# A change to a kernel

A Trainium2 kernel in raw Bass. Each change is traced through the code before it is run; then its result is given, and at the end why.

## The inputs

From the reference program:

~~~python
D_MODEL = 4096
BATCH = 1
SEQ = 256
DEPTH = 1
DEC_BATCH = 8
DEC_SEQ = 8
PAST_LEN = 2048
PAGE_SIZE = 128
W_A = D_MODEL // 4
W_B = D_MODEL // 2
W_C = D_MODEL // 4
MIX = W_A + W_B + W_C
CONV_A = 3
CONV_B = 4
LRU_HEADS = 16
LRU_HD = W_B // LRU_HEADS
LRU_C = 8.0
S5_GROUP = 16
S5_G = W_C // S5_GROUP
S5_P = 64
EPS = 1e-6
SPLITS = (W_A, W_A, W_A, W_A, W_B, W_B, W_C, W_C)
IN_COLS = 4 * W_A + 2 * W_B + 2 * W_C
kernel_name = "hybrid_conv_rglru_s5_decoder_step"
~~~

The reference program's inputs, by name, type and shape:

~~~text
x_prompt: float32 [1, 256, 4096]
x_sample: float32 [8, 8, 4096]
c_prompt: float32 [1, 4096]
c_sample: float32 [8, 4096]
state_conv_a: float32 [1, 8, 2, 1024]
state_conv_b: float32 [1, 8, 3, 2048]
state_lru_h: float32 [1, 8, 2048]
state_s5_re: float32 [1, 8, 64, 64]
state_s5_im: float32 [1, 8, 64, 64]
g_norm: float32 [1, 4096]
w_ada: float32 [1, 4096, 12288]
b_ada: float32 [1, 12288]
w_in: float32 [1, 4096, 10240]
w_conv_a: float32 [1, 3, 1024]
b_conv_a: float32 [1, 1024]
w_conv_b: float32 [1, 4, 2048]
b_conv_b: float32 [1, 2048]
w_rg: float32 [1, 16, 128, 128]
b_rg: float32 [1, 16, 128]
w_ig: float32 [1, 16, 128, 128]
b_ig: float32 [1, 16, 128]
lru_lambda: float32 [1, 2048]
s5_lambda_re: float32 [1, 64, 64]
s5_lambda_im: float32 [1, 64, 64]
s5_log_dt: float32 [1, 64]
s5_b_re: float32 [1, 64, 64, 16]
s5_b_im: float32 [1, 64, 64, 16]
s5_c_re: float32 [1, 64, 16, 64]
s5_c_im: float32 [1, 64, 16, 64]
s5_d: float32 [1, 64, 16]
w_glu: float32 [1, 1024, 1024]
b_glu: float32 [1, 1024]
w_out: float32 [1, 4096, 4096]
g_final: float32 [4096]
~~~

## The kernel

This version passes the check below. Parts that the changes do not touch are left out, as marked.

~~~python
from contextlib import ExitStack
import concourse.bass as bass
import numpy as np
from concourse import mybir
F32 = mybir.dt.float32
F32R = mybir.dt.float32r
ALU = mybir.AluOpType
ACT = mybir.ActivationFunctionType
P = 128
D = 4096
KT = D // P
TP, DB, DS = 256, 8, 8
T = TP + DB * DS
W_A, W_B, W_C = D // 4, D // 2, D // 4
S5_P, S5_I = 64, 16
EPS = 1e-6
COLS = 512
SLAB = 2 * COLS
BLK = COLS // P
# ... lines 20 to 34 stand in the diff
XW = PB - 3
C_BADA, C_G, C_WCA, C_BCA, C_WCB, C_BCB = 0, 96, 128, 152, 160, 224
# ... lines 37 to 48 left out
        self.sem, self.base, self.local = sem, 0, 0
# ... lines 50 to 55 left out
    def enter(self, i, per):
        self.start, self.per = self.now(), per
        self.base, self.local = self.start + i * per, 0
    def leave(self, n):
        assert self.local == self.per, (self.sem.name, self.local, self.per)
        self.base, self.local = self.start + n * self.per, 0
def build(nc, a):
    ctx = ExitStack()
    with ctx:
        def sem(name):
            return ctx.enter_context(nc.semaphore(name))
        ORIGIN, WORDS = 16512, 53208
        def at(name, off, *shape, dt=F32):
            n = int(np.prod(shape))
            assert off + n <= WORDS, name
            t = nc.alloc_sbuf_tensor_at(name, [P, *shape], dt, offset=ORIGIN + 4 * off)
            return t
# ... lines 73 to 78 left out
        NC_ = 8 * SW
        o_act = take(NC_ + 24 * T)
# ... lines 81 to 83 left out
        X = at("x", o_act, KT, T)
        ACTS = at("acts", o_act, NC_ + 24 * T)
        H_HI = at("h_hi", o_h, KT, T, dt=F32R)
        H_LO = at("h_lo", o_h + KT * T, KT, T, dt=F32R)
        RAW = at("w_raw", o_raw, RING, SLAB)
# ... lines 89 to 94 stand in the diff
        SEL, ONES = SELONES[:, 0:9], SELONES[:, 9:9 + P]
        o_s5h0 = take(512)
# ... lines 97 to 117 left out
        MASK = at("s5_mask", s + 2560, SW)
        STEP = at("s5_step", s + 2888, SW)
# ... lines 120 to 125 stand in the diff
        HRI = at("s5_h", s + 4200, 2, SW)
        o_b = o_act + NC_ + 8 * T
        o_s5 = o_b + NC_
        SG = at("silu_c", o_b, 8, SW)
# ... lines 130 to 138 left out
        Y_HI = at("y_hi", s, 8, SW, dt=F32R)
        Y_LO = at("y_lo", s + NC_, 8, SW, dt=F32R)
        ZG = at("z_glu", o_pad, BLK, SW)
        WG = at("w_gates", s, BLK, 2, P)
        PADB = at("pad_b", s + 1024, BLK, PB)
        SGB = at("silu_b", s + 1024, BLK, T)
        XB = at("xb", s + 2416, BLK, XW)
        R = at("lru_r", s + 3792, 2, XW)
        IG = at("lru_i", s + 4480, 2, XW)
        AA = at("lru_a", s + 5168, 2, XW)
        TH = at("lru_t", s + 5856, 2, XW)
# ... lines 150 to 155 left out
        CST = ACTS[:, 0:NC_].rearrange("p (n w) -> p n w", w=SW)
        CSTS = CST[:, :, TP:SW].rearrange("p n (s w) -> p n s w", w=DS + 1)
# ... lines 158 to 160 left out
        BROWS = BROW[:, :, TP:T].rearrange("p n (s w) -> p n s w", w=DS)
        SGS = SG[:, :, TP:SW].rearrange("p n (s w) -> p n s w", w=DS + 1)
        PADAS = PADA[:, :, 2 + TP:PA].rearrange("p n (s w) -> p n s w", w=DS + 2)
        PADBS = PADB[:, :, 3 + TP:PB].rearrange("p n (s w) -> p n s w", w=DS + 3)
        XS = X[:, :, TP:T].rearrange("p n (s w) -> p n s w", w=DS)
        HTS = HT[:, :, TP:T].rearrange("p n (s w) -> p n s w", w=DS)
# ... lines 167 to 176 stand in the diff
            sem, ["w_hi_done", "w_lo_done", "slab_done", "bank_done", "bank_free"])
        sq_done, sqa_done, sum_done, root_done, rstd_done = map(
# ... lines 179 to 191 stand in the diff
                  "hs_out", "lru_staged"])
        out_b, bg_done, convb_staged = sem("out_b"), sem("bg_done"), sem("convb_staged")
        mix_hi_done, mix_lo_done, x_back, gacc_done, gacc_out, gsel_done, gmod_done = map(
            sem, ["mix_hi_done", "mix_lo_done", "x_back", "gacc_done", "gacc_out", "gsel_done", "gmod_done"])
        y_done2, ysq_done, ysum_done, yroot, rstd2_done, fin_dve, fin_pool, out_y = map(
            sem, ["res_done", "ysq_done", "ysum_done", "yroot", "rstd2_done", "fin_dve", "fin_pool", "out_y"])
        ysq_used, lru_act, staged_a, c_done, fin_act = map(sem, ["ysq_used", "lru_act", "staged_a", "c_done", "fin_act"])
# ... lines 199 to 206 left out
        def _(sp):
            for one in from_one:
# ... lines 209 to 221 stand in the diff
            sp.wait_ge(bg_done, 4 + 1)
            sp.wait_ge(lru_staged, 8 + 1)
            sp.wait_ge(convb_staged, 4)
            for n in range(RING):
                sp.dma_start(ADA2[:, n], a["ada"][2 * ADA_J * SPG + n]).then_inc(gate_landed[n], 16)
            with sp.Fori(0, N_O * SPG // RING - 1) as r:
                for n in range(RING):
# ... lines 229 to 231 left out
                    sp.dma_start(ADA2[:, n], a["ada"][2 * ADA_J * SPG + (r + 1) * RING + n]).then_inc(
                        gate_landed[n], 16)
            for g in range(FIN_DVE):
                sp.wait_ge(fin_dve, g + 1)
                sp.dma_start(a["y"][g], X[:, 4 * g:4 * g + 4]).then_inc(out_y, 16)
            for g in range(FIN_DVE, ADA_J):
# ... lines 238 to 264 stand in the diff
            pe.wait_ge(sqa_done, 8)
# ... lines 266 to 297 stand in the diff
                            pe.wait_ge(bbu_ready, u + 1)
                        pe.wait_ge(bu_used, 4 * u + j + 1)
                        r = slice(32 * j, 32 * j + 32)
                        mm(A0[0][:, 0:SW], BBU[r, 0, :], UU[r, :], start=True, stop=True)
                        mm(A0[1][:, 0:SW], BBU[r, 1, :], UU[r, :], start=True, stop=True).then_inc(bu_done, 1)
                    if c in (6, 9, 12, 15):
# ... lines 304 to 309 left out
                        mm(A0[2][r, 0:SW], CC[:, 0, j, :], HRI[:, 0, :], start=True, stop=False)
                        mm(A0[2][r, 0:SW], CC[:, 1, j, :], HRI[:, 1, :], start=False, stop=True).then_inc(y_done, 1)
# ... lines 312 to 323 stand in the diff
                            pe.wait_ge(xb_ready, 2 * i + pr + 1)
                            pe.wait_ge(gates_used, 2 * i + pr + 1)
                            for hd in range(2):
                                for w in range(2):
                                    last = mm(A0[2 * w + hd][:, 0:XW], WG[:, 2 * pr + hd, w, :],
                                              XB[:, 2 * pr + hd, :], start=True, stop=True)
                            last.then_inc(gates_done, 1)
            per = [2] * 4 + [1] * 8 + [0] * 4
            with pe.Fori(0, N_O) as j:
                n = 0
# ... lines 334 to 340 stand in the diff
                            k = 2 * n + kk
                            r = 32 * (k % 4)
                            last = mm(A0[0][r:r + 32, :], CT[:, k, :], ADA2[:, n % RING, kk, :], start=k < 4,
                                      stop=k >= KT - 4)
                        last.then_inc(gate_used, 1)
                        n += 1
                    if c == 13:
                        pe.wait_ge(gacc_out, j + 1)
                        pe.wait_ge(gmod_done, j + 1)
                        for b in range(BLK):
                            last = mm(A0[1][:, 9 * b:9 * b + 9], ACC2[:, b * P:(b + 1) * P], SEL, start=True,
# ... lines 352 to 356 left out
        def _(act):
# ... lines 358 to 362 left out
            def hi(nb, c, first=False):
                act.wait_ge(w_landed[c % RING], 4 * nb + 16 * (c // RING + 1))
                if not first:
                    act.wait_ge(slab_done, nb + c + 1 - RING + 1)
                fn(W_HI[:, c % RING], RAW[:, c % RING].rearrange("p (k n) -> p k n", k=2), ACT.Copy).then_inc(
                    w_hi_done, 1)
            def bank_ready(q, b, nb_next):
                if b < BLK - 1:
                    act.wait_ge(bank_done, 3 * q + b + 1)
                else:
                    act.wait_ge(slab_done, nb_next + 1)
# ... lines 374 to 393 left out
            fn(T0[2][:], T0[2][:], ACT.Exp).then_inc(s5_act, 1)
            act.wait_ge(s5_dve, 2)
            fn(T0[6][:], T0[6][:], ACT.Exp).then_inc(s5_act, 1)
            act.wait_ge(small_in, 16 * 7)
            act.wait_ge(s5_dve, 3)
            fn(NEG8SP[:], NEG8SP[:], ACT.Exp).then_inc(s5_act, 1)
# ... lines 400 to 434 stand in the diff
                then(fn(TCOS[par][:], TCOS[par][:], ACT.Square))
                fn(TCOS[par][:], TCOS[par][:], ACT.Copy, scale=-2.0, bias=1.0)
                fn(TSIN[par][:], TSIN[par][:], ACT.Sin, scale=TWO_PI).then_inc(table_done, 1)
            tables(0, 0)
            with act.Fori(0, 2) as h:
                st.enter(h, 32)
# ... lines 441 to 447 stand in the diff
                            act.wait_ge(bu_done, 4 * u + 1)
                            fn(UU[:], CST[:, u, :], ACT.Copy)
                            fn(BBU[:], BB[:, u], ACT.Copy).then_inc(bbu_ready, 1)
                        if c == 5:
                            act.wait_ge(cc_in, 16 * (u + 1))
                            fn(CC[:, 1], CC[:, 1], ACT.Copy, scale=-1.0).then_inc(cc_ready, 1)
# ... lines 454 to 487 left out
            for c in range(AHEAD, AHEAD + 2 * SPGG):
                hi(SLAB_G, c)
                if c in (6, 10):
                    g = (c - 6) // 4
                    for b in range(BLK):
                        if b == 0 and g == 0:
# ... lines 494 to 500 stand in the diff
            def rows_out(i, pr):
                act.wait_ge(hs_done, 2 * i + pr + 1)
                for hd in range(2):
                    n = 4 * i + 2 * pr + hd
                    fn(BROW[:, n, 0:TP], R[:, hd, 0:TP], ACT.Copy)
                    last = fn(BROWS[:, n], R[:, hd, TP:XW].rearrange("p (s w) -> p s w", w=DS + 3)[:, :, 3:], ACT.Copy)
# ... lines 507 to 515 stand in the diff
                            act.wait_ge(gates_done, 2 * i + pr + 1 + 1)
                            act.wait_ge(hs_out, 2 * i + pr + 1)
                            act.wait_ge(lru_staged, 2 * i + pr + 1)
                            for w, buf, col in ((0, R, C_BRG), (1, IG, C_BIG)):
                                for hd in range(2):
                                    last = fn(buf[:, hd, :], A0[2 * w + hd][:, 0:XW], ACT.Sigmoid,
# ... lines 522 to 524 left out
                            for hd in range(2):
                                n8 = NEG8SP[:, bass.ds(4 * i + 2 * pr + hd, 1)]
                                fn(AA[:, hd, :], R[:, hd, :], ACT.Exp, scale=n8)
                                last = fn(TH[:, hd, :], R[:, hd, :], ACT.Tanh, scale=n8)
                            last.then_inc(lru_act, 1)
                            act.wait_ge(lru_act, 4 * i + 2 * pr + 1)
                            fn(R[:], AA[:], ACT.Square).then_inc(lru_act, 1)
                        if g == 1 and c in (12, 17):
                            pr = c // 17
                            act.wait_ge(root_in, 2 * i + pr + 1)
# ... lines 535 to 552 stand in the diff
                if i == 4:
# ... lines 554 to 556 left out
                dst = H_HI[:, 4 * i:4 * i + 4, :]
# ... lines 558 to 564 left out
            def group_o(j, last_group):
                nb = SLAB_O + j * SPG
                for c in range(AHEAD, SPG if last_group else AHEAD + SPG):
                    hi(nb, c)
                    if c == 15:
                        act.wait_ge(gate_used, 16 * (j + 1))
                        fn(ACC2[:], A0[0][:], ACT.Copy).then_inc(gacc_out, 1)
# ... lines 572 to 578 stand in the diff
                    act.wait_ge(ysq_used, 4 * j + max(b - 1, 0) + 1)
                    fn(SQO[:, b % 2, :], X[:, 4 * j + b, :], ACT.Square).then_inc(ysq_done, 1)
            with act.Fori(0, N_O - 1) as j:
# ... lines 582 to 585 left out
            for g in range(FIN_DVE, ADA_J):
                for b in range(BLK):
                    k = 4 * g + b
                    act.wait_ge(fin_pool, k - 4 * FIN_DVE + 1)
                    last = fn(X[:, k, :], X[:, k, :], ACT.Copy, scale=PAR[:, C_GF + k:C_GF + k + 1])
                last.then_inc(fin_act, 1)
        @block.vector
        def _(dve):
            tt, ts, stt = nc.vector.tensor_tensor, nc.vector.tensor_scalar, nc.vector.scalar_tensor_tensor
            st = dve_step
            MUL, ADD, SUB = ALU.mult, ALU.add, ALU.subtract
# ... lines 597 to 599 left out
            def lo(nb, c):
                dve.wait_ge(w_hi_done, nb + c + 1)
                tt(W_LO[:, c % RING], RAW[:, c % RING].rearrange("p (k n) -> p k n", k=2),
                   W_HI[:, c % RING].bitcast(F32), SUB).then_inc(w_lo_done, 1)
# ... lines 604 to 672 left out
            then(tt(MAG[:, w], FI[:, w], B_RE[:, w], MUL))
# ... lines 674 to 681 stand in the diff
                dve.wait_ge(h_hi_done, j + 1)
# ... lines 683 to 688 stand in the diff
                for kk in range(BLK):
                    ts(HT[:, kk, 0:TP], HT[:, kk, 0:TP], MOD[:, 1, kk, 0:1], MOD[:, 0, kk, 0:1], MUL, ADD)
                then(tt(HTS[:], HTS[:], MOD[:, 1, :, 1:9].unsqueeze(3).to_broadcast([P, BLK, DB, DS]), MUL))
                tt(HTS[:], HTS[:], MOD[:, 0, :, 1:9].unsqueeze(3).to_broadcast([P, BLK, DB, DS]), ADD).then_inc(
                    ht_done, 1)
# ... lines 694 to 705 stand in the diff
                qr, qi = Q[par][:, 0, :], Q[par][:, 1, :]
                bu_re, bu_im = A0[0][:, 0:SW], A0[1][:, 0:SW]
# ... lines 708 to 716 left out
                then(nc.vector.tensor_copy(Q[par][:, :, TP:SW:DS + 1], S5H0[:, t, :, :]))
                dve.wait_ge(coef_done, t + 1)
                nc.vector.tensor_tensor_scan(qr, COEF[:], qr, 0.0, MUL, ADD)
# ... lines 720 to 726 stand in the diff
                then(ts(AROWS[:, n], PADAS[:, b, :, 0:DS], col(C_WCA + n), col(C_BCA + n), MUL, ADD))
                for k in (1, 2):
                    stt(AROW[:, n, 0:TP], PADA[:, b, k:k + TP], col(C_WCA + 8 * k + n), AROW[:, n, 0:TP], MUL, ADD)
# ... lines 730 to 736 left out
            with dve.Fori(0, 2) as h:
                st.enter(h, 16 * 4 + 4 * 4 - 1)
                dve.wait_ge(pada_ready, h + 1)
                for m in range(4):
                    u = 4 * h + m
                    nb = SLAB_A + u * SPG
                    for c in range(AHEAD, AHEAD + SPG):
# ... lines 744 to 746 left out
                        if m == 2 and c in (5, 8, 11, 14):
# ... lines 748 to 759 stand in the diff
                    stt(CST[:, u, :], CST[:, u, :], col(C_S5D + u), A0[2][:, 0:SW], MUL, ADD).then_inc(y_sum, 1)
            st.leave(2)
            for i in range(4):
                dve.wait_ge(y_hi_done, i + 1)
                tt(Y_LO[:, 2 * i:2 * i + 2, :], CST[:, 2 * i:2 * i + 2, :], Y_HI[:, 2 * i:2 * i + 2, :].bitcast(F32),
                   SUB).then_inc(y_lo_done, 1)
            for c in range(AHEAD, AHEAD + 2 * SPGG):
# ... lines 767 to 773 stand in the diff
            def conv_b(i, hd):
                n = 4 * i + hd
                ins = ts(XB[:, hd, :], PADB[:, hd, 0:XW], col(C_WCB + n), col(C_BCB + n), MUL, ADD)
# ... lines 777 to 780 left out
            def lru(i, pr):
# ... lines 782 to 787 left out
                for hd in range(2):
                    last = nc.vector.tensor_tensor_scan(R[:, hd, :], AA[:, hd, :], TH[:, hd, :], 0.0, MUL, ADD)
                last.then_inc(hs_done, 1)
# ... lines 791 to 804 stand in the diff
                            pr = c // 17
                            dve.wait_ge(lru_act, 4 * i + 2 * pr + 2)
# ... lines 807 to 815 stand in the diff
            for i in range(8):
                dve.wait_ge(mix_hi_done, i + 1)
                dst, hi_ = H_LO[:, 4 * i:4 * i + 4, :], H_HI[:, 4 * i:4 * i + 4, :].bitcast(F32)
# ... lines 819 to 826 left out
            def group_o(j, last_group):
                for c in range(AHEAD, SPG + (2 if last_group else AHEAD)):
                    if c < SPG or not last_group:
                        lo(SLAB_O + j * SPG, c)
                    if c == 16:
                        dve.wait_ge(gsel_done, j + 1)
                        tt(MOD[:, 2], A0[1][:, 0:36].rearrange("p (b n) -> p b n", n=9),
# ... lines 834 to 840 stand in the diff
                then(tt(OTS[:], OTS[:], MOD[:, 2, :, 1:9].unsqueeze(3).to_broadcast([P, BLK, DB, DS]), MUL))
                rows = XS[:, bass.ds(4 * j, BLK)]
                tt(rows, rows, OTS[:], ADD).then_inc(y_done2, 1)
# ... lines 844 to 861 left out
        def _(pool):
            tt, ts, copy = nc.gpsimd.tensor_tensor, nc.gpsimd.tensor_scalar, nc.gpsimd.tensor_copy
            st = pool_step
            MUL, ADD, SUB = ALU.mult, ALU.add, ALU.subtract
            def wait(sem_, value):
                pool.wait_ge(sem_, value)
                if not isinstance(value, int):
                    pool.sem_inc(pool_passed, 1)
# ... lines 870 to 875 left out
            def frac(t, par):
                sin, cos = TSIN[par][:], TCOS[par][:]
                then(copy(TURN[:], MAGF[:, 1, bass.ds(t, 1)]))
                then(ts(sin, STEP[:], TURN[:], 1.0, MUL, MUL))
# ... lines 880 to 888 stand in the diff
            with pool.Fori(0, 2) as h:
                st.enter(h, 4 * (4 * 8 - 1))
                wait(ag_done, h + 1)
                pad_a(h)
                for m in range(4):
# ... lines 894 to 918 left out
                    if m == 2:
                        wait(conva_done, h + 1)
                        copy(STG_A[:, :, :, 0], PADA[:, :, TP:PA:DS + 2])
                        copy(STG_A[:, :, :, 1], PADA[:, :, TP + 1:PA:DS + 2]).then_inc(staged_a, 1)
                        wait(staged_a, h + 1)
                        pool.dma_start(a["o_ca"][h], STG_A[:]).then_inc(out_a, 16)
                        wait(out_a, 16 * (h + 1))
            st.leave(2)
# ... lines 927 to 937 stand in the diff
                wait(convb_staged, i + 1)
                pool.dma_start(a["o_cb"][i], STG_B[:]).then_inc(out_b, 16)
                for pr in range(2):
                    wait(hs_done, 2 * i + pr + 1)
                    copy(STG_H[:, 2 * pr:2 * pr + 2, :], R[:, :, TP - 1:XW:DS + 3]).then_inc(lru_staged, 1)
                wait(lru_staged, 2 * i + 2 + 1)
# ... lines 944 to 960 left out
def slabs(w, starts, rows):
    out = []
    for s in starts:
        blk = np.stack([w[r:r + P, s:s + COLS] for r in rows])
        out.append(blk.reshape(len(rows) // 2, 2, P, COLS).transpose(0, 2, 1, 3).reshape(-1, P, SLAB))
    return np.concatenate(out)
# ... lines 967 to 972 left out
def kernel(**inputs):
# ... lines 974 to 976 left out
    f32 = np.float32
# ... lines 978 to 986 stand in the diff
    xT = channel_major(tok).transpose(0, 2, 1)
    cT = np.zeros((P, KT, 32), f32)
# ... lines 989 to 1006 left out
        by = v.reshape(8, 4, P)
# ... lines 1008 to 1028 left out
    nc = bacc.Bacc("TRN2", target_bir_lowering=False, num_devices=1)
    aps = {k[3:]: nc.dram_tensor(k, v.shape, mybir.dt.from_np(v.dtype), kind="ExternalInput").ap()
# ... lines 1031 to 1036 stand in the diff
    y = y.transpose(3, 0, 2, 1).reshape(T, D)
    ca = ca.transpose(3, 4, 0, 2, 1).reshape(9, 2, W_A)
# ... lines 1039 to 1045 left out
~~~

## The check

Each version is built for the chip and then run in the instruction-level simulator with its race detector on. The run must end, and the outputs must be finite and agree with the reference within bounds. A version can fail by a data race, a semaphore race, a deadlock, NaN or inf, wrong values, a read of memory that it has not written, or a refusal by the build. The simulator fills memory that was never written with NaN and refuses most reads of bytes that still belong to an earlier tile.

## Change 1, to the kernel above

~~~diff
--- before.py
+++ after.py
@@ -20,15 +20,23 @@
 SPG = KT // 2
 AHEAD = 3
 RING = 4
-N_U, N_A, N_G, N_B, N_O = 4, 8, 2, 8, 8
-SLAB_U = 0
-SLAB_A = SLAB_U + N_U * SPG
+SPH = SPG // 2
+SPGG = W_C // P // 2
+N_P, N_U, N_A, N_G, N_B, N_O = 8, 4, 8, 2, 8, 8
+SLAB_U = N_P * SPH
+SLAB_A = SLAB_U + N_U * SPH
 SLAB_G = SLAB_A + N_A * SPG
-SPGG = W_C // P // 2
 SLAB_B = SLAB_G + N_G * SPGG
-SLAB_O = SLAB_B + N_B * SPG
+SPB = SPH + SPG
+SLAB_O = SLAB_B + N_B // 2 * SPB
 SLABS = SLAB_O + N_O * SPG
+Q_U = N_P
+Q_A = Q_U + N_U
+Q_G = Q_A + N_A
+Q_B = Q_G + N_G
+Q_O = Q_B + N_B
 ADA_J = 8
+ADA_1 = ADA_J // 2
 SW = TP + DB * (DS + 1)
 PA = 2 + TP + DB * (DS + 2)
 PB = 3 + TP + DB * (DS + 3)
@@ -89,6 +97,7 @@
         W_HI = at("w_hi", o_w, RING, 2, COLS, dt=F32R)
         W_LO = at("w_lo", o_w + RING * SLAB, RING, 2, COLS, dt=F32R)
         ADA = at("ada_ring", o_w, 2 * RING, 2, COLS)
+        ADAX = at("ada_ring_x", o_act, RING, 2, COLS)
         CT = at("c_T", take(KT * 32), KT, 32)
         PAR = at("par", take(N_PAR), N_PAR)
         SELONES = at("sel_ones", take(9 + P), 9 + P)
@@ -120,6 +129,10 @@
         RSTD = at("rstd", s + 3216, T)
         HT = at("h_tmp", s + 3536, BLK, T)
         ACCS = at("ada_acc", s + 4816, COLS)
+        o_part = (WORDS - 4 * XW) // 8 * 8
+        assert o_part >= s + 4816 + COLS
+        PART_C = at("part_c", o_part, BLK, SW)
+        PART_B = at("part_b", o_part, BLK, XW)
         COEF = at("s5_coef", s + 3216, SW)
         TMPD = at("s5_tmpd", s + 3544, SW)
         TMPP = at("s5_tmpp", s + 3872, SW)
@@ -167,10 +180,14 @@
         OTS = OT[:, :, TP:T].rearrange("p n (s w) -> p n s w", w=DS)
         M = ctx.enter_context(nc.psum_tensor("m", [P, BLK, 512], F32))
         A0 = [ctx.enter_context(nc.psum_tensor(f"aux{i}", [P, 512], F32)) for i in range(4)]
+        PART_CS = PART_C[:, :, TP:SW].rearrange("p n (s w) -> p n s w", w=DS + 1)
+        PART_BS = PART_B[:, :, TP:XW].rearrange("p n (s w) -> p n s w", w=DS + 3)
         MS = M[:, :, TP:T].rearrange("p n (s w) -> p n s w", w=DS)
         small_in, x_in, s5_in = sem("small_in"), sem("x_in"), sem("s5_in")
         w_landed = [sem(f"w_landed{i}") for i in range(RING)]
         ada_landed = [sem(f"ada_landed{i}") for i in range(2 * RING)]
+        adax_landed = [sem(f"adax_landed{i}") for i in range(RING)]
+        part_free, part_out, part_c_in, part_b_in = map(sem, ["part_free", "part_out", "part_c_in", "part_b_in"])
         gate_landed = [sem(f"gate_landed{i}") for i in range(RING)]
         ada_used, gate_used = sem("ada_used"), sem("gate_used")
         w_hi_done, w_lo_done, slab_done, bank_done, bank_free = map(
@@ -179,13 +196,14 @@
             sem, ["sq_done", "sqa_done", "sum_done", "root_done", "rstd_done"])
         acc_done, acc_out, sel_done, ht_done, h_hi_done, h_lo_done = map(
             sem, ["acc_done", "acc_out", "sel_done", "ht_done", "h_hi_done", "h_lo_done"])
-        s5_act, s5_dve, bb_ready, strips_ready = map(sem, ["s5_act", "s5_dve", "bb_ready", "strips_ready"])
+        s5_act, s5_dve, bb_ready = map(sem, ["s5_act", "s5_dve", "bb_ready"])
         frac_done, table_done, coef_done, bbu_ready, cc_in, cc_ready = map(
             sem, ["frac_done", "table_done", "coef_done", "bbu_ready", "cc_in", "cc_ready"])
         bu_done, bu_used, q_done, hs5_done, y_done, y_sum, staged_s, out_s = map(
             sem, ["bu_done", "bu_used", "q_done", "hs5_done", "y_done", "y_sum", "staged_s", "out_s"])
         pada_ready, conva_done, ab_done, ag_done, out_a = map(
             sem, ["pada_ready", "conva_done", "ab_done", "ag_done", "out_a"])
+        silu_done = sem("silu_done")
         gelu_done, y_hi_done, y_lo_done, z_used = map(sem, ["gelu_done", "y_hi_done", "y_lo_done", "z_used"])
         wg_in, padb_ready, xb_ready, gates_done, gates_used, root_in, roots, hs_done, hs_out, lru_staged = map(
             sem, ["wg_in", "padb_ready", "xb_ready", "gates_done", "gates_used", "root_in", "roots", "hs_done",
@@ -209,13 +227,31 @@
                 sp.sem_inc(one, 1)
             for n in range(2 * RING):
                 sp.dma_start(ADA[:, n], a["ada"][n]).then_inc(ada_landed[n], 16)
-            with sp.Fori(1, 2 * ADA_J * SPG // (2 * RING)) as r:
+            with sp.Fori(1, 2 * ADA_1 * SPG // (2 * RING)) as r:
                 for n in range(2 * RING):
                     sp.wait_ge(ada_used, r * 2 * RING + n + 1 - 2 * RING)
                     sp.dma_start(ADA[:, n], a["ada"][r * 2 * RING + n]).then_inc(ada_landed[n], 16)
+            first = 2 * ADA_1 * SPG
             for n in range(RING):
                 sp.dma_start(RAW[:, n], a["w"][n]).then_inc(w_landed[n], 16)
-            with sp.Fori(1, SLAB_O // RING + 1) as r:
+            for n in range(RING):
+                if n == 0:
+                    sp.wait_ge(ht_done, 3 + 1)
+                if n == 3:
+                    sp.wait_ge(ht_done, 4 + 1)
+                sp.dma_start(ADAX[:, n], a["ada"][first + n]).then_inc(adax_landed[n], 16)
+            with sp.Fori(0, first // (2 * RING) - 1) as r:
+                for n in range(RING):
+                    for m in (2 * n, 2 * n + 1):
+                        sp.wait_ge(ada_used, first + r * 2 * RING + m + 1)
+                        sp.dma_start(ADAX[:, m % RING], a["ada"][first + RING + r * 2 * RING + m]).then_inc(
+                            adax_landed[m % RING], 16)
+                    sp.wait_ge(w_lo_done, r * RING + n + 1)
+                    sp.dma_start(RAW[:, n], a["w"][(r + 1) * RING + n]).then_inc(w_landed[n], 16)
+            for n in range(RING):
+                sp.wait_ge(ada_used, 2 * first - 2 * RING + n + 1)
+                sp.dma_start(ADAX[:, n], a["ada"][2 * first - RING + n]).then_inc(adax_landed[n], 16)
+            with sp.Fori(N_P * SPH // RING, SLAB_O // RING + 1) as r:
                 for n in range(RING):
                     sp.wait_ge(w_lo_done, r * RING + n + 1 - RING)
                     sp.dma_start(RAW[:, n], a["w"][r * RING + n]).then_inc(w_landed[n], 16)
@@ -238,27 +274,28 @@
                 sp.wait_ge(fin_act, g + 1 - FIN_DVE)
                 sp.dma_start(a["y"][g], X[:, 4 * g:4 * g + 4]).then_inc(out_y, 16)
             sp.wait_ge(out_y, 16 * ADA_J)
+            sp.wait_ge(part_out, 16 * N_P)
             sp.wait_ge(out_s, 16 * 8)
             sp.wait_ge(out_a, 16 * 2)
             sp.wait_ge(out_b, 32 * 4)
         @block.tensor
         def _(pe):
             mm = nc.tensor.matmul
-            def slab(nb, c, nk, q, hi, lo, width):
+            def slab(nb, c, nk, q, hi, lo, width, k0=0):
                 pe.wait_ge(w_lo_done, nb + c + 1)
                 s_ = c % RING
                 for b in range(BLK):
                     if c == 0:
                         pe.wait_ge(bank_free, 4 * q + b + 1)
                     for kk in range(2):
-                        k = 2 * c + kk
+                        k = k0 + 2 * c + kk
                         w_hi = W_HI[:, s_, kk, b * P:(b + 1) * P]
                         w_lo = W_LO[:, s_, kk, b * P:(b + 1) * P]
                         out = M[:, b, 0:width]
-                        mm(out, w_hi, hi[:, k, :], start=k == 0, stop=False)
+                        mm(out, w_hi, hi[:, k, :], start=k == k0, stop=False)
                         mm(out, w_hi, lo[:, k, :], start=False, stop=False)
-                        last = mm(out, w_lo, hi[:, k, :], start=False, stop=k == nk - 1)
-                    if k == nk - 1 and b < BLK - 1:
+                        last = mm(out, w_lo, hi[:, k, :], start=False, stop=k == k0 + nk - 1)
+                    if k == k0 + nk - 1 and b < BLK - 1:
                         last.then_inc(bank_done, 1)
                 last.then_inc(slab_done, 1)
             pe.wait_ge(small_in, 16 * 7)
@@ -266,32 +303,44 @@
             for i in range(4):
                 last = mm(A0[3][:, 0:T], ONES, SQA[:, i * T:(i + 1) * T], start=i == 0, stop=i == 3)
             last.then_inc(sum_done, 1)
-            with pe.Fori(0, ADA_J) as j:
+            def ada_slab(part, sl, slot):
+                for kk in range(2):
+                    k = 2 * sl + kk
+                    r = 32 * (k % 4)
+                    last = mm(A0[part][r:r + 32, :], CT[:, k, :], slot[:, kk, :], start=k < 4, stop=k >= KT - 4)
+                last.then_inc(ada_used, 1)
+            def ada_sum(j, part):
+                pe.wait_ge(acc_out, 2 * j + part + 1)
+                pe.wait_ge(ht_done, j + 1)
+                for b in range(BLK):
+                    last = mm(A0[2 + part][:, 9 * b:9 * b + 9], ACCS[:, b * P:(b + 1) * P], SEL, start=True, stop=True)
+                last.then_inc(sel_done, 1)
+            with pe.Fori(0, ADA_1) as j:
                 for part in range(2):
                     for sl in range(SPG):
                         pe.wait_ge(ada_landed[sl % 8], 64 * j + 32 * part + 16 * (sl // 8 + 1))
-                        for kk in range(2):
-                            k = 2 * sl + kk
-                            r = 32 * (k % 4)
-                            last = mm(A0[part][r:r + 32, :], CT[:, k, :], ADA[:, sl % 8, kk, :], start=k < 4,
-                                      stop=k >= KT - 4)
-                        last.then_inc(ada_used, 1)
-                    pe.wait_ge(acc_out, 2 * j + part + 1)
-                    pe.wait_ge(ht_done, j + 1)
+                        ada_slab(part, sl, ADA[:, sl % 8])
                     if part == 0:
                         pe.wait_ge(rstd_done, 1)
-                    for b in range(BLK):
-                        last = mm(A0[2 + part][:, 9 * b:9 * b + 9], ACCS[:, b * P:(b + 1) * P], SEL, start=True,
-                                  stop=True)
-                    last.then_inc(sel_done, 1)
+                    ada_sum(j, part)
+            with pe.Fori(0, ADA_J - ADA_1) as jj:
+                for part in range(2):
+                    for c in range(SPH):
+                        for sl in (2 * c, 2 * c + 1):
+                            pe.wait_ge(adax_landed[sl % RING], 128 * jj + 64 * part + 16 * (sl // RING + 1))
+                            ada_slab(part, sl, ADAX[:, sl % RING])
+                        if c % 2 == 0:
+                            pe.wait_ge(h_lo_done, c // 2 + 1 + 1)
+                        slab((2 * jj + part) * SPH, c, KT // 2, 2 * jj + part, H_HI, H_LO, T)
+                    ada_sum(jj + ADA_1, part)
             with pe.Fori(0, N_U) as g:
-                for c in range(SPG):
+                for c in range(SPH):
                     if c % 2 == 0:
-                        pe.wait_ge(h_lo_done, c // 2 + 1 + 1)
-                    slab(SLAB_U + g * SPG, c, KT, g, H_HI, H_LO, T)
+                        pe.wait_ge(h_lo_done, ADA_1 + c // 2 + 1 + 1)
+                    slab(SLAB_U + g * SPH, c, KT // 2, Q_U + g, H_HI, H_LO, T, k0=KT // 2)
             with pe.Fori(0, N_A) as u:
                 for c in range(SPG):
-                    slab(SLAB_A + u * SPG, c, KT, N_U + u, H_HI, H_LO, T)
+                    slab(SLAB_A + u * SPG, c, KT, Q_A + u, H_HI, H_LO, T)
                     if c in (0, 3, 6, 9):
                         j = c // 3
                         if j == 0:
@@ -312,12 +361,13 @@
             with pe.Fori(0, N_G) as g:
                 for c in range(SPGG):
                     pe.wait_ge(y_lo_done, c + 1)
-                    slab(SLAB_G + g * SPGG, c, 8, N_U + N_A + g, Y_HI, Y_LO, SW)
+                    slab(SLAB_G + g * SPGG, c, 8, Q_G + g, Y_HI, Y_LO, SW)
             with pe.Fori(0, N_B // 2) as i:
-                for g in range(2):
-                    for c in range(SPG):
-                        slab(SLAB_B + (2 * i + g) * SPG, c, KT, N_U + N_A + N_G + 2 * i + g, H_HI, H_LO, T)
-                        if g == 1 and c in (5, 11):
+                for c in range(SPH):
+                    slab(SLAB_B + i * SPB, c, KT // 2, Q_B + 2 * i, H_HI, H_LO, T, k0=KT // 2)
+                for c in range(SPG):
+                        slab(SLAB_B + i * SPB + SPH, c, KT, Q_B + 2 * i + 1, H_HI, H_LO, T)
+                        if c in (5, 11):
                             pr = c // 6
                             if pr == 0:
                                 pe.wait_ge(wg_in, 16 * (i + 1))
@@ -334,7 +384,7 @@
                 for c in range(SPG):
                     if c % 2 == 0:
                         pe.wait_ge(mix_lo_done, c // 2 + 1)
-                    slab(SLAB_O + j * SPG, c, KT, N_U + N_A + N_G + N_B + j, H_HI, H_LO, T)
+                    slab(SLAB_O + j * SPG, c, KT, Q_O + j, H_HI, H_LO, T)
                     for _ in range(per[c]):
                         pe.wait_ge(gate_landed[n % RING], 64 * j + 16 * (n // RING + 1))
                         for kk in range(2):
@@ -400,35 +450,44 @@
             act.wait_ge(s5_dve, 4)
             fn(T0[7][:], T0[5][:], ACT.Sin).then_inc(s5_act, 1)
             fn(T0[8][:], T0[5][:], ACT.Sin, scale=0.5).then_inc(s5_act, 1)
-            with act.Fori(0, ADA_J) as j:
-                for part in range(2):
-                    act.wait_ge(ada_used, 32 * j + 16 * (part + 1))
-                    act.wait_ge(sel_done, 2 * j + part + 1)
-                    fn(ACCS[:], A0[part][:], ACT.Copy).then_inc(acc_out, 1)
-                act.wait_ge(bb_ready, 1)
+            def acc_copy(j, part):
+                act.wait_ge(ada_used, 32 * j + 16 * (part + 1))
+                act.wait_ge(sel_done, 2 * j + part + 1)
+                fn(ACCS[:], A0[part][:], ACT.Copy).then_inc(acc_out, 1)
+            def h_hi(j):
                 act.wait_ge(ht_done, j + 1 + 1)
                 fn(H_HI[:, bass.ds(4 * j, 4), :], HT[:], ACT.Copy).then_inc(h_hi_done, 1)
-            act.wait_ge(ada_used, 2 * ADA_J * SPG)
+            with act.Fori(0, ADA_1 - 1) as j:
+                for part in range(2):
+                    acc_copy(j, part)
+                act.wait_ge(bb_ready, 1)
+                h_hi(j)
+            for part in range(2):
+                acc_copy(ADA_1 - 1, part)
+            act.wait_ge(ada_used, 2 * ADA_1 * SPG)
             for c in range(AHEAD):
                 hi(0, c, first=True)
-            with act.Fori(0, 2) as g:
-                nb = SLAB_U + g * SPG
-                for c in range(AHEAD, AHEAD + SPG):
-                    hi(nb, c)
-                for b in range(BLK):
-                    bank_ready(g, b, nb + SPG)
-                    if b == 0:
-                        act.wait_ge(strips_ready, 1)
-                    fn(CST[:, 4 * g + b, 0:TP], M[:, b, 0:TP], ACT.Copy)
-                    fn(CSTS[:, 4 * g + b, :, 1:], MS[:, b], ACT.Copy).then_inc(bank_free, 1)
-            with act.Fori(0, 2) as g:
-                nb = SLAB_U + (2 + g) * SPG
-                for c in range(AHEAD, AHEAD + SPG):
-                    hi(nb, c)
-                for b in range(BLK):
-                    bank_ready(2 + g, b, nb + SPG)
-                    fn(SG[:, 4 * g + b, 0:TP], M[:, b, 0:TP], ACT.Silu)
-                    fn(SGS[:, 4 * g + b, :, 1:], MS[:, b], ACT.Silu).then_inc(bank_free, 1)
+            h_hi(ADA_1 - 1)
+            for start, buf, samples in ((0, PART_C, PART_CS), (2, PART_B, PART_BS[:, :, :, 3:])):
+                off = 1 if start == 0 else 0
+                with act.Fori(start, start + 2) as jj:
+                    for part in range(2):
+                        n = 2 * jj + part
+                        for c in range(AHEAD, AHEAD + SPH):
+                            hi(n * SPH, c)
+                        acc_copy(jj + ADA_1, part)
+                        act.wait_ge(part_free, n + 1)
+                        for b in range(BLK):
+                            bank_ready(n, b, n * SPH + SPH)
+                            fn(buf[:, b, 0:TP], M[:, b, 0:TP], ACT.Copy)
+                            fn(samples[:, b, :, off:] if off else samples[:, b], MS[:, b], ACT.Copy).then_inc(
+                                bank_free, 1)
+                    h_hi(jj + ADA_1)
+            with act.Fori(0, N_U) as g:
+                for c in range(AHEAD, AHEAD + SPH):
+                    hi(SLAB_U + g * SPH, c)
+            act.wait_ge(bank_free, 4 * (Q_U + N_U) + 4)
+            fn(SG[:], SG[:], ACT.Silu).then_inc(silu_done, 1)
             def tables(par, tile):
                 act.wait_ge(frac_done, tile + 1)
                 then(fn(TCOS[par][:], TSIN[par][:], ACT.Sin, scale=TWO_PI / 2))
@@ -441,7 +500,7 @@
                 for m in range(4):
                     u = 4 * h + m
                     nb = SLAB_A + u * SPG
-                    q = N_U + u
+                    q = Q_A + u
                     for c in range(AHEAD, AHEAD + SPG):
                         hi(nb, c)
                         if c == 3:
@@ -494,7 +553,7 @@
                             act.wait_ge(ag_done, 2 + 1)
                         if b == 0 and g == 1:
                             act.wait_ge(z_used, 1)
-                        bank_ready(N_U + N_A + g, b, SLAB_G + 4 * (g + 1))
+                        bank_ready(Q_G + g, b, SLAB_G + 4 * (g + 1))
                         n = 4 * g + b
                         fn(ZG[:, b, :], M[:, b, 0:SW], ACT.Sigmoid, bias=PAR[:, C_BGLU + n:C_BGLU + n + 1]).then_inc(
                             bank_free, 1)
@@ -507,9 +566,9 @@
                 last.then_inc(hs_out, 1)
             with act.Fori(0, 4) as i:
                 for g in range(2):
-                    nb = SLAB_B + (2 * i + g) * SPG
-                    q = N_U + N_A + N_G + 2 * i + g
-                    for c in range(AHEAD, AHEAD + SPG):
+                    nb = SLAB_B + i * SPB + g * SPH
+                    q = Q_B + 2 * i + g
+                    for c in range(AHEAD, AHEAD + (SPG if g else SPH)):
                         hi(nb, c)
                         if g == 1 and c in (9, 15):
                             pr = c // 15
@@ -535,18 +594,12 @@
                             fn(TH[:], TH[:], ACT.Sqrt, scale=-1.0).then_inc(roots, 1)
                         if g == 1 and c == 14:
                             rows_out(i, 0)
-                    for b in range(BLK):
-                        if b == 0 and g == 0:
-                            act.wait_ge(padb_ready, i + 1)
-                        if b == 0 and g == 1:
-                            act.wait_ge(convb_staged, i + 1)
-                            act.wait_ge(xb_ready, 2 * i + 2)
-                        bank_ready(q, b, nb + SPG)
-                        if g == 0:
-                            fn(PADB[:, b, 3:3 + TP], M[:, b, 0:TP], ACT.Copy)
-                            fn(PADBS[:, b, :, 3:], MS[:, b], ACT.Copy).then_inc(bank_free, 1)
-                        else:
-                            fn(SGB[:, b, :], M[:, b, 0:T], ACT.Silu).then_inc(bank_free, 1)
+                for b in range(BLK):
+                    if b == 0:
+                        act.wait_ge(convb_staged, i + 1)
+                        act.wait_ge(xb_ready, 2 * i + 2)
+                    bank_ready(q, b, nb + SPG)
+                    fn(SGB[:, b, :], M[:, b, 0:T], ACT.Silu).then_inc(bank_free, 1)
                 rows_out(i, 1)
             act.wait_ge(slab_done, SLAB_O + 1)
             for i in range(8):
@@ -572,7 +625,7 @@
                 for b in range(BLK):
                     if b == 0:
                         act.wait_ge(y_done2, j + 1)
-                    bank_ready(N_U + N_A + N_G + N_B + j, b, nb + SPG)
+                    bank_ready(Q_O + j, b, nb + SPG)
                     fn(OT[:, b, :], M[:, b, 0:T], ACT.Copy).then_inc(bank_free, 1)
                 act.wait_ge(y_done2, j + 1 + 1)
                 for b in range(BLK):
@@ -674,8 +727,7 @@
             tt(BB[:, :, 1, :], by_unit(U3), by_unit(MAG), ADD).then_inc(bb_ready, 1)
             dve.wait_ge(bb_ready, 1)
             dve.wait_ge(rstd_done, 1)
-            with dve.Fori(0, ADA_J) as j:
-                st.enter(j, 3)
+            def h_tmp(j):
                 dve.wait_ge(h_lo_done, j + 1)
                 dve.wait_ge(sel_done, 2 * j + 1 + 1)
                 tt(MOD[:, 0], A0[2][:, 0:36].rearrange("p (b n) -> p b n", n=9), bias9(C_BADA + 4 * j), ADD)
@@ -683,6 +735,7 @@
                 for kk in range(BLK):
                     ins = stt(HT[:, kk, :], X[:, 4 * j + kk, :], col(C_G + 4 * j + kk), RSTD[:], MUL, MUL)
                 then(ins)
+            def h_rows(j):
                 dve.wait_ge(sel_done, 2 * j + 2 + 1)
                 then(stt(MOD[:, 1], A0[3][:, 0:36].rearrange("p (b n) -> p b n", n=9), 1.0,
                          bias9(C_BADA + 32 + 4 * j), ADD, ADD))
@@ -694,12 +747,40 @@
                 dve.wait_ge(h_hi_done, j + 1 + 1)
                 tt(H_LO[:, bass.ds(4 * j, BLK), :], HT[:], H_HI[:, bass.ds(4 * j, BLK), :].bitcast(F32),
                    SUB).then_inc(h_lo_done, 1)
-            st.leave(ADA_J)
+            with dve.Fori(0, ADA_1 - 1) as j:
+                st.enter(j, 3)
+                h_tmp(j)
+                h_rows(j)
+            st.leave(ADA_1 - 1)
+            h_tmp(ADA_1 - 1)
             for c in range(AHEAD):
                 lo(0, c)
-            with dve.Fori(0, N_U) as g:
-                for c in range(AHEAD, AHEAD + SPG):
-                    lo(SLAB_U + g * SPG, c)
+            h_rows(ADA_1 - 1)
+            with dve.Fori(0, ADA_J - ADA_1) as jj:
+                st.enter(jj, 3)
+                for c in range(AHEAD, AHEAD + 2 * SPH):
+                    lo(2 * jj * SPH, c)
+                    if c == AHEAD + SPH + 1:
+                        h_tmp(jj + ADA_1)
+                h_rows(jj + ADA_1)
+            st.leave(ADA_J - ADA_1)
+            def bank_ready(q, b, nb_next):
+                if b < BLK - 1:
+                    dve.wait_ge(bank_done, 3 * q + b + 1)
+                else:
+                    dve.wait_ge(slab_done, nb_next + 1)
+            for part, (strip, samples) in enumerate(((CST, CSTS), (SG, SGS))):
+                with dve.Fori(0, 2) as g:
+                    nb = SLAB_U + (2 * part + g) * SPH
+                    for c in range(AHEAD, AHEAD + SPH):
+                        lo(nb, c)
+                    for b in range(BLK):
+                        if b == 0:
+                            dve.wait_ge(part_c_in, 16 * (2 * part + g + 1))
+                        bank_ready(Q_U + 2 * part + g, b, nb + SPH)
+                        row, few = strip[:, 4 * g + b, 0:TP], samples[:, 4 * g + b, :, 1:]
+                        tt(row, row, M[:, b, 0:TP], ADD)
+                        tt(few, few, MS[:, b], ADD).then_inc(bank_free, 1)
             def freed(q, b):
                 return 4 * q + b + 1 + BLK
             def turn(t, par):
@@ -720,7 +801,7 @@
                 nc.vector.tensor_tensor_scan(qi, COEF[:], qi, 0.0, MUL, ADD).then_inc(q_done, 1)
             def conv_a(h, b):
                 n = 4 * h + b
-                dve.wait_ge(bank_free, freed(N_U + 4 * h + 1, b))
+                dve.wait_ge(bank_free, freed(Q_A + 4 * h + 1, b))
                 tt(PADA[:, b, 2:2 + TP], PADA[:, b, 2:2 + TP], AROW[:, n, 0:TP], MUL)
                 then(tt(PADAS[:, b, :, 2:], PADAS[:, b, :, 2:], AROWS[:, n], MUL))
                 ts(AROW[:, n, 0:TP], PADA[:, b, 0:TP], col(C_WCA + n), col(C_BCA + n), MUL, ADD)
@@ -748,12 +829,12 @@
                             conv_a(h, c // 3 - 1)
                         if m == 3 and c == 5:
                             dve.wait_ge(conva_done, h + 1)
-                            dve.wait_ge(bank_free, freed(N_U + 4 * h + 2, 3))
+                            dve.wait_ge(bank_free, freed(Q_A + 4 * h + 2, 3))
                             rows = AROW[:, bass.ds(4 * h, BLK), :]
                             tt(rows, rows, TMPA[:], MUL).then_inc(ab_done, 1)
                     if m == 3:
                         dve.wait_ge(ab_done, h + 1)
-                        dve.wait_ge(bank_free, freed(N_U + 4 * h + 3, 3))
+                        dve.wait_ge(bank_free, freed(Q_A + 4 * h + 3, 3))
                         rows = AROW[:, bass.ds(4 * h, BLK), :]
                         tt(rows, rows, TMPA[:], MUL).then_inc(ag_done, 1)
                     dve.wait_ge(y_done, 4 * u + 4 + 1)
@@ -767,7 +848,7 @@
                 lo(SLAB_G, c)
                 if c in (6, 10):
                     g = (c - 6) // 4
-                    dve.wait_ge(bank_free, freed(N_U + N_A + g, 3))
+                    dve.wait_ge(bank_free, freed(Q_G + g, 3))
                     tt(SG[:, 4 * g:4 * g + 4, :], SG[:, 4 * g:4 * g + 4, :], ZG[:], MUL).then_inc(z_used, 1)
             dve.wait_ge(z_used, 2)
             tt(CST[:], CST[:], SG[:], MUL).then_inc(c_done, 1)
@@ -791,14 +872,14 @@
             with dve.Fori(0, 4) as i:
                 st.enter(i, 3 * 4 + 2 + 2 * 3)
                 for g in range(2):
-                    nb = SLAB_B + (2 * i + g) * SPG
-                    for c in range(AHEAD, AHEAD + SPG):
+                    nb = SLAB_B + i * SPB + g * SPH
+                    for c in range(AHEAD, AHEAD + (SPG if g else SPH)):
                         lo(nb, c)
                         if g == 1 and c in (4, 8):
                             pr = c // 8
                             if pr == 0:
                                 dve.wait_ge(gates_done, 2 * i + 1)
-                                dve.wait_ge(bank_free, freed(N_U + N_A + N_G + 2 * i, 3))
+                                dve.wait_ge(bank_free, freed(Q_B + 2 * i, 3))
                             then(conv_b(i, 2 * pr))
                             conv_b(i, 2 * pr + 1).then_inc(xb_ready, 1)
                         if g == 1 and c in (11, 17):
@@ -807,9 +888,16 @@
                             stt(TH[:], R[:], 1.0, TH[:], ADD, MUL).then_inc(root_in, 1)
                         if g == 1 and c == 13:
                             lru(i, 0)
+                    if g == 0:
+                        dve.wait_ge(padb_ready, i + 1)
+                        for b in range(BLK):
+                            bank_ready(Q_B + 2 * i, b, nb + SPH)
+                            row, few = PADB[:, b, 3:3 + TP], PADBS[:, b, :, 3:]
+                            tt(row, row, M[:, b, 0:TP], ADD)
+                            tt(few, few, MS[:, b], ADD).then_inc(bank_free, 1)
                 lru(i, 1)
                 dve.wait_ge(hs_out, 2 * i + 2 + 1)
-                dve.wait_ge(bank_free, freed(N_U + N_A + N_G + 2 * i + 1, 3))
+                dve.wait_ge(bank_free, freed(Q_B + 2 * i + 1, 3))
                 rows = BROW[:, bass.ds(4 * i, BLK), :]
                 tt(rows, rows, SGB[:], MUL).then_inc(bg_done, 1)
             st.leave(4)
@@ -834,7 +922,7 @@
                            bias9(C_BADA + 64 + 4 * j), ADD).then_inc(gmod_done, 1)
                 dve.wait_ge(gmod_done, j + 1 + 1)
                 dve.wait_ge(x_back, 16 * 8)
-                dve.wait_ge(bank_free, freed(N_U + N_A + N_G + N_B + j, 3))
+                dve.wait_ge(bank_free, freed(Q_O + j, 3))
                 for b in range(BLK):
                     row = X[:, 4 * j + b, 0:TP]
                     stt(row, OT[:, b, 0:TP], MOD[:, 2, b, 0:1], row, MUL, ADD)
@@ -880,9 +968,17 @@
                 then(ts(cos, sin, 1.0, ROUND, MUL, ADD))
                 then(ts(cos, cos, 1.0, -ROUND, MUL, ADD))
                 tt(sin, sin, cos, SUB).then_inc(frac_done, 1)
+            for start, buf, dst in ((0, PART_C, a["part_c"]), (4, PART_B, a["part_b"])):
+                with pool.Fori(0, 4) as n:
+                    nc.gpsimd.memset(buf[:], 0.0).then_inc(part_free, 1)
+                    wait(bank_free, 4 * n + 4 * start + 8)
+                    pool.dma_start(dst[n], buf[:]).then_inc(part_out, 16)
+                    wait(part_out, 16 * n + 16 * start + 16)
             wait(h_lo_done, ADA_J + 1)
-            nc.gpsimd.memset(CST[:, :, TP:SW:DS + 1], 0.0)
-            nc.gpsimd.memset(SG[:, :, TP:SW:DS + 1], 0.0).then_inc(strips_ready, 1)
+            wait(ada_used, 2 * ADA_J * SPG)
+            for g in range(4):
+                dst = CST if g < 2 else SG
+                pool.dma_start(dst[:, 4 * (g % 2):4 * (g % 2) + 4], a["part_c"][g]).then_inc(part_c_in, 16)
             wait(bb_ready, 1)
             frac(0, 0)
             frac(1, 1)
@@ -927,11 +1023,13 @@
             wait(slab_done, SLAB_B + 1)
             with pool.Fori(0, 4) as i:
                 wait(bg_done, i + 1)
+                pool.dma_start(PADB[:, :, 3:PB], a["part_b"][i]).then_inc(part_b_in, 16)
+                wait(part_b_in, 16 * (i + 1))
                 nc.gpsimd.memset(PADB[:, :, 0:3], 0.0)
                 copy(PADBS[:, :, :, 0:3], CBST[:, bass.ds(4 * i, BLK)]).then_inc(padb_ready, 1)
                 wait(gates_done, 2 * i + 1)
                 pool.dma_start(WG[:], a["wg"][i]).then_inc(wg_in, 16)
-                wait(bank_free, 4 * (N_U + N_A + N_G + 2 * i) + 8)
+                wait(bank_free, 4 * (Q_B + 2 * i) + 8)
                 copy(STG_B[:, :, :, 0], PADB[:, :, TP:PB:DS + 3])
                 copy(STG_B[:, :, :, 1], PADB[:, :, TP + 1:PB:DS + 3])
                 copy(STG_B[:, :, :, 2], PADB[:, :, TP + 2:PB:DS + 3]).then_inc(convb_staged, 1)
@@ -978,9 +1076,14 @@
     l = {k: v[0] for k, v in x.items() if v.shape[0] == 1 and k not in ("x_prompt", "c_prompt")}
     starts, rows = layouts()
     kt = [P * k for k in range(KT)]
+    lower, upper = kt[:KT // 2], kt[KT // 2:]
+    b_x, b_g = starts[12::2], starts[13::2]
     w = np.concatenate([
-        slabs(l["w_in"], starts[:12], kt), slabs(l["w_glu"], [0, COLS], kt[:8]), slabs(l["w_in"], starts[12:], kt),
+        slabs(l["w_in"], starts[:4] + b_x, lower), slabs(l["w_in"], starts[:4], upper),
+        slabs(l["w_in"], starts[4:12], kt), slabs(l["w_glu"], [0, COLS], kt[:8]),
+        *(part for i in range(4) for part in (slabs(l["w_in"], [b_x[i]], upper), slabs(l["w_in"], [b_g[i]], kt))),
         slabs(l["w_out"], [COLS * j for j in range(8)], rows)])
+    assert len(w) == SLABS
     order = [c for j in range(8) for c in (COLS * j, D + COLS * j)] + [2 * D + COLS * j for j in range(8)]
     ada = slabs(l["w_ada"], order, kt)
     tok = np.concatenate([x["x_prompt"][0], x["x_sample"].reshape(DB * DS, D)])
@@ -1031,6 +1134,8 @@
            for k, v in arrays.items()}
     for k, shape in _OUTS.items():
         aps[k] = nc.dram_tensor(f"out_{k}", shape, F32, kind="ExternalOutput").ap()
+    for k, width in (("part_c", SW), ("part_b", XW)):
+        aps[k] = nc.dram_tensor(k, (4, P, BLK, width), F32, kind="Internal").ap()
     build(nc, aps)
     r = run_bass_kernel_spmd(nc, [arrays], core_ids=[0]).results[0]
     y, ca, cb, lru, s5 = (np.asarray(r[f"out_{k}"]) for k in _OUTS)
~~~

### Trace

1. Hunks, in order.
- Constants: new SLAB_*/Q_* offsets, SPH=8, SPB=24, ADA_1=4.
- Buffers: `ADAX` over `o_act`; `PART_C`/`PART_B` at `o_part`.
- Semaphores: adax_landed[4], part_free, part_out, part_c_in, part_b_in, silu_done; strips_ready goes.
- SP: ada streaming split, `ADAX` and `RAW` loads interleaved, `part_out` drained.
- PE: `slab` gains k0; ada work merges with half-depth slabs; U and B-x become upper halves.
- ACT: partial sums into PART_C/PART_B; in-place Silu of SG.
- DVE: h_tmp/h_rows split; adds M to CST, SG, PADB and increments bank_free.
- Pool: PART zeroing, spill to DRAM, reload into CST, SG, PADB.
- Host: slab order, two Internal DRAM tensors.

2. Slab numbering. SLAB_U=64, SLAB_A=96, SLAB_G=224, SLAB_B=232, SLAB_O=328. The old SLAB_O was also 64+128+8+128=328. Every group starts at a multiple of 4 (232+24i, plus 8), so `c % RING` is still the global slot and `4 * nb + 16 * (c // RING + 1)` the right landing count. Host order: U and B-x lower halves (8×8), U upper, A, glu, then per i 8+16. It matches.

3. Does ADAX overwrite X too early? X tiles are 320 words and a slot is 1024, so slots 0 to 2 end in tile 9 and slot 3 covers part of tiles 9 to 12. Slots 0-2 follow `ht_done, 3 + 1`, so groups 0 to 2 (tiles 0-11) are consumed. Slot 3 follows `ht_done, 4 + 1`, so group 3 is too. Later groups read tile 16 up. Closed.

4. ADAX slot counts. The first 4 loads are offsets 0-3. The loop has 128/8-1=15 trips; trip r, m loads offset 4+8r+m into slot m%4 after `ada_used, first + r * 2 * RING + m + 1`, the use of offset 8r+m, the slot's previous tenant. First trip: offset 4 after count 129. Middle, r=7, m=3: offset 63 after 188, the use of 59. Last block: 124+n after 249+n, the use of 120+n. PE waits `128 * jj + 64 * part + 16 * (sl // RING + 1)`, 4 loads per slot per part. One load per slot is outstanding at a time. Closed.

5. Can SP's interleaving deadlock? In trip r, n, ada use reaches offset 8r+2n+1, which PE does just before W slab 4r+n. Earlier W slabs were loaded in the previous trip. `w_lo_done, r * RING + n + 1` needs slab 4r+n converted; its `hi` needs PE done with slab 4r+n-4. ACT stops after local slab 10 for `acc_copy`; hi(10) needs slab 6 done and slab 10 loaded, which waits for ada offsets 12, 13, used before slab 6. Then offsets 14, 15 and slab 7 follow, then `ada_sum`. No cycle. The loop loads W slabs 4 to 63; the next Fori begins at 16*4=64.

6. DVE placement of h_tmp. For jj=0, `h_tmp(4)` follows lo(12) and waits sel_done 10, the part 0 sum. hi(12) needs slab 8, which follows that sum. `h_rows(4)` needs sum (4,1), after slab 15; lo(18) needs hi(18), hence slab 14 only. PE's `ht_done, j + 1` for j=4 is 5, met by `h_rows(3)`. The step count is 3 (one `then` in h_tmp, two in h_rows). Closed.

7. Are all H tiles ready for the early slabs? PE waits `h_lo_done, c // 2 + 1 + 1`; c=6 gives 5, groups 0-3, and k runs 0 to 15. U waits ADA_1 + c//2 + 2, up to 9, for k 16 to 31. Closed.

8. PART buffers. o_part = 53208-1376 = 51832, with 1312 words of PART_C and 1376 of PART_B; both fit. The assert only compares with ACCS. Tiles in left-out lines could lie there during setup; not decidable from the print. In the loop, memset increments part_free, ACT waits `part_free, n + 1`, Pool waits `4 * n + 4 * start + 8` (n=0: 8; last: 36), the count after four releases of each group from a base of 4, then DMAs out and waits part_out. Views: 72=8*9 and 88=8*11, with 8 samples each. Gaps are zeroed. Closed apart from the unseen tiles.

9. bank_free's group releases now come from two engines. Can a wait mix them? DVE's first release, q=8, follows PE's last slab of q=8, whose first slab waited 4*8+4=36, all of ACT's q=7. ACT's q=12 follows PE's wait of 52, all of DVE's q=11. B alternates the same way. `act.wait_ge(bank_free, 4 * (Q_U + N_U) + 4)` is also 52, so the SG Silu follows every SG add. Closed.

10. Reload of CST and SG. Pool waits h_lo_done 9 and ada_used 256, so X and ADAX are dead. Then it issues four DMAs back to back:
`pool.dma_start(dst[:, 4 * (g % 2):4 * (g % 2) + 4], a["part_c"][g]).then_inc(part_c_in, 16)`
Nothing waits between them, so all four can be in flight on one semaphore. DVE consumes it by prefix: `dve.wait_ge(part_c_in, 16 * (2 * part + g + 1))`, thus 16, 32, 48, 64. Does 16 prove that load 0 landed? The Trainium skill's DMA page says each transfer's 16 engines post their +1 independently, that two in-flight DMAs sharing a semaphore let a wait pass on the later one's increments, and asks for one semaphore per in-flight slot. Twelve increments of load 0 and four of load 1 meet 16 while part of CST tiles 0-3 is unwritten. The same holds at 32 and 48; only 64 is sound.

11. Does something else order load 0 before DVE's first add? The add also waits `bank_ready`, which comes from PE slabs that depend on H and weights, not on these DMAs. Pool waits on part_c_in nowhere. That DVE arrives about eight slabs later is timing, not order. Being all on the Pool queue does not help either: the DMA page denies completion order even for one queue. The suspicion stands, and it is a property of the program rather than of one schedule.

12. Remaining places. The PADB reload uses part_b_in, but each DMA is followed by `wait(part_b_in, 16 * (i + 1))`; single flight. Its target follows `slab_done, SLAB_B + 1` and bg_done, and DVE's add follows padb_ready. PADB[:, :, 3:PB] is 344 wide, as PART_B. part_out is likewise one at a time, and orders the DRAM write before the reload. New DVE adds have one PSUM input and write SBUF, which is legal.

13. Weighing. Ring, bank and H accounting close; PART's neighbours are partly unseen. The certain fault is part_c_in: four unordered DMA completions on one semaphore with intermediate waits at 16, 32 and 48. The detector should object to the semaphore, before wrong values show, since in practice the loads probably land early. The forecast is a semaphore race, with a data race on CST as its alternative name.

Verdict before the run: it fails with a semaphore race (chance of passing: 10 in 100).

### Result

The version failed with a semaphore race.

~~~text
SemaphoreRace: DVE (I-9522) waits for semaphore $121 part_c_in >= 16, which can be met by Pool (I-8165) (incremented it to 16) and also by Pool (I-8168) (incremented it to 64): on hardware the wait may pass after either.
~~~

## Trying a fix

Step 10 found it: the DVE wait for `part_c_in >= 16` on $121 can pass after I-8165 or I-8168, two of Pool's overlapping reloads. The wait must count all four, 64. Waiting once for all keeps the reloads together; `part_b_in` and `part_out` already have one transfer in flight.

~~~diff
--- before.py
+++ after.py
@@ -777,5 +777,5 @@
                     for b in range(BLK):
                         if b == 0:
-                            dve.wait_ge(part_c_in, 16 * (2 * part + g + 1))
+                            dve.wait_ge(part_c_in, 16 * 4)
                         bank_ready(Q_U + 2 * part + g, b, nb + SPH)
                         row, few = strip[:, 4 * g + b, 0:TP], samples[:, 4 * g + b, :, 1:]
~~~

Four transfers add exactly 64, so no subset of them can meet the new wait, and every later add into CST or SG follows it. The reloads wait only for `h_lo_done` and `ada_used`, both complete without these adds, so no cycle arises. What remains is a fault the first one hid, most likely PART_C over setup tiles in left-out lines, or a race in the moved Pool work. The printed orders of `bank_free` hold, so passing is more likely than not. Chance of passing: 77 in 100.

The patched version passed the check.

The passing run confirms the cause and that the total is a sound count; the patched version was not run on a chip. The patch cures the fault. The try says that the reloads wait only for `h_lo_done` and `ada_used`; in Pool's program order they also follow the spill loops' waits on `bank_free` (up to 36) and `part_out`, which need none of these adds either, so there is still no cycle. The patch gives up the overlap of the first adds with the later reloads. "The wait must count all four, 64" is too strong: a wait in Pool after each load, with DVE's prefix waits kept, or one semaphore per load would also supply the order.

## Why change 1 failed

A wait on a shared count short of the full total proves the transfer it counts only if no increment of a later transfer can help to meet it. The Trainium skill's DMA page gives the ground: a transfer's engines finish independently. Before the change ACT wrote M straight into CST with `ACT.Copy` and into SG with `ACT.Silu`, after `strips_ready`, so no reload existed there.

A run on a chip could go wrong: `tt(row, row, M[:, b, 0:TP], ADD)` could read stale CST, and a late load could overwrite the sum (not run).

The trace in hindsight. Step 10 decided it, with step 11 ruling out any other order between the loads and DVE's add. Recounted: SLAB_O = 64+32+128+8+96 = 328; the interleaved loop makes 15 trips; the `part_c_in` waits of the failing version are 16, 32, 48 and 64.

Step 8 left tiles in left-out lines open. The patched version keeps PART_C and PART_B at the same offset, and the simulator found no fault there; that settles nothing for a chip. The ring, `bank_free` and PADB accounting of steps 4, 5, 9 and 12 likewise stands unchanged in the patched version. No second fault showed.

To carry over. When a change issues several DMAs on one semaphore and a consumer waits for intermediate multiples of 16, check that the issuer waits for each before starting the next, or starts the next only after the consumer's wait has passed, or that each load has its own semaphore, or else let the consumer wait for the full total; one queue does not order their completions.
